# A change to a kernel

A Trainium2 kernel in raw Bass. Each change is traced through the code before it is run; then its result is given, and at the end why.

## The inputs

From the reference program:

~~~python
D_MODEL = 1024
BATCH = 1
SEQ = 256
DEPTH = 2
CHUNK = 64
QBLOCK = 128
HG_HEADS = 4
HG_DK = 128
HG_DV = 128
HG_WIDTH = HG_HEADS * HG_DK
SA_HEADS = 8
SA_DH = 64
SA_WIDTH = SA_HEADS * SA_DH
SA_LATENT = 128
IDX_HEADS = 4
IDX_DIM = 64
TOPK_MAX = 256
SB_HEADS = 8
SB_DH = 64
SB_WIDTH = SB_HEADS * SB_DH
N_BRANCH = 3
BRANCH_WIDTH = 512
D_FF = 2816
N_EXPERTS = 8
TOP_K_EXPERTS = 2
D_FF_EXPERT = 2816
N_DENSE = (DEPTH + 1) // 2
N_MOE = DEPTH // 2
PLE_DIM = 256
EPS = 1e-6
IN_SPLITS = (HG_WIDTH, HG_WIDTH, HG_HEADS * HG_DV, HG_HEADS * HG_DV,
             SA_WIDTH, SA_LATENT, IDX_HEADS * IDX_DIM, IDX_DIM, IDX_HEADS,
             SB_WIDTH, SB_WIDTH, SB_WIDTH, N_BRANCH * D_MODEL)
IN_WIDTH = sum(IN_SPLITS)
kernel_name = "hybrid_hgrn2_dsa_stickbreak_moe_block"
F32 = jnp.float32
_drawn_inputs = setup_inputs
def setup_inputs(seed: int = 0) -> dict:
    key = jax.random.key(seed)
    ks = jax.random.split(key, 24)
    D = D_MODEL
    def nrm(k, shape, fan_in):
        return jax.random.normal(k, shape, F32) * (fan_in ** -0.5)
    def gain(k, shape):
        return 1.0 + 0.02 * jax.random.normal(k, shape, F32)
    return {
        "x": jax.random.normal(ks[0], (BATCH, SEQ, D), F32),
        "p": jax.random.normal(ks[1], (DEPTH, BATCH, SEQ, PLE_DIM), F32),
        "lb_param": 0.1 * jax.random.normal(ks[2], (DEPTH, HG_WIDTH), F32),
        "norm_mix": gain(ks[3], (DEPTH, D)),
        "w_in": nrm(ks[4], (DEPTH, D, IN_WIDTH), D),
        "hg_onorm": gain(ks[5], (DEPTH, HG_DV)),
        "sa_cnorm": gain(ks[6], (DEPTH, SA_LATENT)),
        "sa_wk": nrm(ks[7], (DEPTH, SA_LATENT, SA_DH), SA_LATENT),
        "sa_wv": nrm(ks[8], (DEPTH, SA_LATENT, SA_DH), SA_LATENT),
        "w_branch": nrm(ks[9], (DEPTH, N_BRANCH, BRANCH_WIDTH, D), BRANCH_WIDTH),
        "w_out": nrm(ks[10], (DEPTH, D, D), D),
        "norm_ffn": gain(ks[11], (DEPTH, D)),
        "dense_wg": nrm(ks[12], (N_DENSE, D, D_FF), D),
        "dense_wu": nrm(ks[13], (N_DENSE, D, D_FF), D),
        "dense_wd": nrm(ks[14], (N_DENSE, D_FF, D), D_FF),
        "moe_router": nrm(ks[15], (N_MOE, D, N_EXPERTS), D),
        "moe_wg": nrm(ks[16], (N_MOE, N_EXPERTS, D, D_FF_EXPERT), D),
        "moe_wu": nrm(ks[17], (N_MOE, N_EXPERTS, D, D_FF_EXPERT), D),
        "moe_wd": nrm(ks[18], (N_MOE, N_EXPERTS, D_FF_EXPERT, D), D_FF_EXPERT),
        "norm_ple": gain(ks[19], (DEPTH, D)),
        "ple_gate": nrm(ks[20], (DEPTH, D, D), D),
        "ple_proj": nrm(ks[21], (DEPTH, PLE_DIM, D), PLE_DIM),
        "norm_final": gain(ks[22], (D,)),
    }
def setup_inputs(seed=0):
    import zlib
    import numpy as np
    out = dict(_drawn_inputs(seed))
    spreads = {}
    factors = {'lb_param': 5.36,
     'hg_onorm': 3.237,
     'sa_cnorm': 3.633,
     'norm_ple': 6.096,
     'norm_final': 2.832}
    for name, (base, spread) in spreads.items():
        noise = np.random.default_rng([zlib.crc32(name.encode()), seed]).standard_normal(out[name].shape)
        drawn = base * np.exp(spread * noise) if base else spread * noise
        out[name] = __import__('jax').numpy.asarray(drawn.astype(out[name].dtype))
    for name, factor in factors.items():
        out[name] = (out[name] * factor).astype(out[name].dtype)
    return out
~~~

## The kernel

This version passes the check below. Parts that the changes do not touch are left out, as marked.

~~~python
import concourse.bass as bass
from concourse import mybir
from contextlib import ExitStack
P = 128
SEQ, D = 256, 1024
DEPTH = 2
NT = SEQ // P
KC = D // P
WIDTH = 512
HG_H, SA_H, SB_H, DH, IDX_H = 4, 8, 8, 64, 4
TOPK = 64
FF = 2816
FS = 256
NS = FF // FS
NE = 8
Q = 32
NB = (3, 2, 3, 2, 3, 2, 3, 2)
CAPS = [Q * n for n in NB]
# ... lines 19 to 46 left out
MOE_ORDER += [("gate", 1, 0), ("gate", 1, 1), ("gate", 1, 2), ("down", 0, 0), ("gate", 1, 3), ("down", 1, 0), ("up", 1, 0),
              ("up", 1, 1), ("down", 2, 0), ("up", 1, 2), ("up", 1, 3), ("down", 3, 0)]
MOE_ORDER += [("gate", 2, 0), ("gate", 2, 1), ("gate", 2, 2), ("down", 4, 0), ("gate", 2, 3), ("down", 5, 0), ("up", 2, 0),
              ("up", 2, 1), ("up", 2, 2), ("up", 2, 3)]
MOE_ORDER += [("down", j, 0) for j in range(6, NS)]
# ... lines 52 to 63 left out
for last in range(M0 - WR, M0):
# ... lines 65 to 87 left out
def build(nc, x, p, lb_param, norm_mix, w_in, hg_onorm, sa_cnorm, sa_wk, sa_wv, w_branch, w_out,
# ... lines 89 to 94 left out
    with ctx:
        def sb(name, cols, dt=f32):
            return ctx.enter_context(nc.sbuf_tensor(name, [P, cols], dt))
        def sem(name):
            return ctx.enter_context(nc.semaphore(name))
# ... lines 100 to 115 left out
        ident, later, ones = sb("ident", P), sb("later", P), sb("ones", P)
# ... lines 117 to 125 left out
        psel = ahi[:, 4608:4864]
        biggest, spare, order = sb("biggest", 1, i32), sb("spare", 1), sb("expert_order", NE, u32)
        ps = ctx.enter_context(nc.psum_tensor("ps", [P, 8 * 512], f32))
        def bank(b, n=512, off=0):
            return ps[:, b * 512 + off:b * 512 + off + n]
# ... lines 131 to 149 left out
        T = ZHG + 4096
        def wk(off, n):
            return arena[:, off:off + n]
# ... lines 153 to 162 left out
        def u_nat(t):
            return wk(ZHG + 1024 + t * D, D)
        def onorm(layer):
            return gains[:, 6 * KC + layer:6 * KC + layer + 1]
        def gain(r, c):
            o = 2 * KC * (r % 3) + KC * (r // 3) + c
            return gains[:, o:o + 1]
# ... lines 170 to 187 left out
        hi_ready, lo_ready, gemm_done = sem("hi_ready"), sem("lo_ready"), sem("gemm_done")
        acc_out_act, acc_out_dve = sem("acc_out_act"), sem("acc_out_dve")
        squares, rstd_ready, u_ready = sem("squares"), sem("rstd_ready"), sem("u_ready")
        at_ready, at_hi, at_lo = sem("aT_ready"), sem("aT_hi"), sem("aT_lo")
        out_tile0, h_tile0 = sem("out_tile0"), sem("h_tile0_ready")
        h_half, merged_ready, down_half = sem("h_half_ready"), sem("merged_ready"), sem("down_half_done")
        ple_gate_ready, h_last, vt_psum = sem("ple_gate_ready"), sem("h_last_parts"), sem("vT_psum")
        router_landed = sem("router_landed")
        pe_step, act_step, dve_step = sem("pe_step"), sem("act_step"), sem("dve_step")
        even_heads = sem("even_heads")
        sb_sig, sb_masked = sem("sb_sig"), sem("sb_masked")
        c_squares, c_rstd, c_ready = sem("c_squares"), sem("c_rstd"), sem("c_ready")
        sa_relu, sa_neg_max, sa_exp = sem("sa_relu"), sem("sa_neg_max"), sem("sa_exp")
        hg_sig, hg_gsig, hg_gs, hg_x = sem("hg_sig"), sem("hg_gsig"), sem("hg_gs"), sem("hg_x")
        hg_ss, hg_rstd = sem("hg_ss"), sem("hg_rstd")
# ... lines 203 to 208 stand in the diff
        sel_ready, pos_done, pos_ready, total_done = (sem("sel_ready"), sem("pos_done"), sem("pos_ready"),
                                                      sem("total_done"))
        proj_done, proj_kept = sem("proj_done"), sem("proj_kept")
        last_combined, out_scaled = sem("last_combined"), [sem("out_scaled0"), sem("out_scaled1")]
        gate_tile0 = sem("gate_tile0")
        onehot, turned_out = sem("onehot"), sem("turned_places_out")
        gathered, x_act, x_dve = sem("gathered"), sem("x_out_act"), sem("x_out_dve")
        m_silu, m_ff, m_tr, m_fft = sem("moe_silu"), sem("moe_ff"), sem("moe_ffT_psum"), sem("moe_ffT")
        m_y, m_y_moved, order_ready = sem("moe_y"), sem("moe_y_moved"), sem("order_ready")
        spread, turned, combined, added = (sem("spread_places"), sem("places_turned"), sem("expert_combined"),
                                           sem("expert_added"))
        stored = sem("stored")
        o_landed, o_used, o_onehot, o_gathered, o_ct = (sem("over_landed"), sem("over_used"), sem("over_onehot"),
                                                        sem("over_gathered"), sem("over_combT"))
        o_tokens, o_up, o_silu, o_ff, o_tr = (sem("over_tokens"), sem("over_up"), sem("over_silu"), sem("over_ff"),
# ... lines 224 to 252 left out
        for j in range(1, NS):
            ORDER += [("up", j, 0), ("up", j, 1), ("down", j - 1, 0)]
        ORDER += [("down", NS - 1, 0)]
        def moe_granule(e, k):
# ... lines 257 to 261 left out
            if kind == "down":
# ... lines 263 to 266 left out
        def ff_granule(k, part, wg, wu, down):
            kind, j, q = ORDER[k]
            if kind == "down":
                return wide(down(j))
# ... lines 271 to 293 left out
        def upto(steps, layer, i):
            return layer * len(steps) + sum(s <= i for s in steps)
# ... lines 296 to 314 left out
        def up_bank(j):
            return 6 if j == 1 else 2
        def turned_bank(j):
            return 4 if j == 0 else 6 + j % 2
        LOGITS, COMB, SEL, POS = T, T + 32, T + 64, T + 96
        TOP, GAP = T + 128, T + 160
        SEL_RSTD = GAP + 52
        VO, FFTO = T + 3072, T + 4096
        SIL, FFN_, CPN, CSB, Y = T + 256, T + 512, T + 768, T + 1024, T + 1536
        SPREAD, YM = T + 256, T + 6656
        VT = T + 5120
        XG = T + 5120
        PT, PT_LO = (4096, 4096), (4096, 1536)
        sil, ff = ff_area[:, 0:768], ff_area[:, 768:1536]
        def row(e):
# ... lines 330 to 335 stand in the diff
            return slice(Q * i, Q * i + Q)
        def ffT(d, n=768, first=0):
            return ffT_area[:, 768 * (d % 2) + first:768 * (d % 2) + first + n]
        def rounds(e):
            return NB[e] - 1
        def round_no(e, d, n):
            return sum(PAIRS * rounds(f) for f in range(e)) + d * rounds(e) + n
        def sorting(first, n):
            return ffT_area[:, 1536 + first:1536 + first + n]
        def by_rank(first, e, t):
            return sorting(first + NE * t + RANK[e], 1)
        LAST_BANKS = (0, 1, 4, 5)
        PROJ_BANKS = (1, 3, 5, 7)
        def proj_sums(half, t=None):
            a = raw(PROJ_SLOT)[:, half * 1024:half * 1024 + 1024]
# ... lines 351 to 388 left out
        def _(sp):
# ... lines 390 to 462 left out
            for t in range(NT):
                sp.wait_ge(out_scaled[t], t + 1)
                sp.dma_start(out[0, t * P:(t + 1) * P, :], u_nat(t)).then_inc(stored, 16)
            sp.wait_ge(stored, 16 * NT)
        @block.gpsimd
        def _(pool):
# ... lines 469 to 473 left out
            link(pool.memset(ident[:, :], 0.0))
# ... lines 475 to 477 left out
            pool.affine_select(out=ident[:, :], in_=ident[:, :], compare_op=ALU.not_equal, fill=1.0,
# ... lines 479 to 483 left out
            def build_masks():
# ... lines 485 to 487 left out
                link(pool.tensor_copy(mf[:, 0:P], ident[:, :]))
# ... lines 489 to 538 left out
        def _(act):
            def copy(dst, src):
                return nc.scalar.activation(dst, src, ACT.Copy)
            def split_hi(ring, src, w):
                for o, v in zip(halves(whi, ring, w), halves(src, 0, w)):
                    copy(o, v).then_inc(hi_ready, 1)
# ... lines 545 to 568 left out
            def hi_of_transposes(kind, half, r=None):
                for b in range(2):
# ... lines 571 to 573 left out
                    if r is None:
                        copy(ahi[:, o:o + 512], src).then_inc(at_hi, 2)
                        continue
                    for i in range(2):
                        last = nc.scalar.activation(ahi[:, o + i * SEQ:o + (i + 1) * SEQ], src[:, i * SEQ:(i + 1) * SEQ], ACT.Copy,
                                                    scale=gain(r, 4 * half + 2 * b + i))
                    last.then_inc(at_hi, 2)
            def gate_of(layer, half):
                act.wait_ge(gemm_done, G_PLE0 + 2 * half + 3 if layer == 0 else M0 + N_MOE + 2 * half + 2)
                for t in range(NT):
                    nc.scalar.activation(wk(T + half * 1024 + t * 512, 512), bank(GATE[half] + t), ACT.Sigmoid,
                                         scale=rstd(3 * layer + 2, t)).then_inc(ple_gate_ready, 1)
            def sb_sigmoids(part, first):
                keep, beta = wk(K0 if part != 1 else K1, 1024), wk(BETA + 1024 * part, 1024)
                nc.scalar.activation(keep, bank(first, 1024), ACT.Sigmoid, scale=-SCALE).then_inc(sb_sig, 1)
                nc.scalar.activation(beta, bank(first, 1024), ACT.Sigmoid, scale=SCALE).then_inc(sb_sig, 1)
            def exps(layer, part):
                heads, n, off, col = SA_PARTS[part]
                act.wait_ge(sa_neg_max, 3 * layer + part + 1)
                for i in range(heads):
                    v = wk(PB + off + i * n, n)
                    last = nc.scalar.activation(v, v, ACT.Exp, bias=nmx[:, col + i:col + i + 1], scale=SCALE,
                                                accum_out=sums[:, col + i:col + i + 1])
                last.then_inc(sa_exp, 1)
            def mixer(layer, i):
                if i <= 21 and i != 13 or i >= 31:
                    act.wait_ge(pe_step, layer * N_STEPS + i + 1)
                if i == 0:
                    act.wait_ge(pool_consts, 5)
                    copy(wk(QT, 1024), bank(4, 1024)).then_inc(act_step, 1)
# ... lines 604 to 607 left out
                elif i in (4, 6, 8):
# ... lines 609 to 611 left out
                    copy(wk(dst, 1024), bank(first, 1024)).then_inc(act_step, 1)
                elif i == 5:
                    copy(wk(IQT, 512), bank(4))
                    copy(wk(IKT, 256), bank(5, 256)).then_inc(act_step, 1)
# ... lines 616 to 625 left out
                elif i == 10:
                    copy(ahi[:, 2048:3072], bank(4, 1024)).then_inc(act_step, 1)
                elif i == 11:
                    copy(wk(SQT, 1024), bank(6, 1024)).then_inc(act_step, 1)
                elif i == 12:
                    copy(wk(KT2, 512), bank(6)).then_inc(act_step, 1)
                elif i == 14:
                    exps(layer, 0)
                elif i in (16, 17, 18):
                    copy(wk((PT0, PT1[0], PT1[1])[i - 16], 1024), bank((4, 6, 4)[i - 16], 1024)).then_inc(act_step, 1)
                    if i == 16:
                        exps(layer, 2)
                elif i in (19, 20):
                    copy(sa_out(ahi, i - 19), sa_sum(i - 19)).then_inc(act_step, 1)
                elif i == 21:
                    nc.scalar.activation(wk(HF, 1024), bank(4, 1024), ACT.Sigmoid).then_inc(hg_sig, 1)
                    nc.scalar.activation(wk(HK, 1024), bank(4, 1024), ACT.Sigmoid, scale=-1.0).then_inc(hg_sig, 1)
                    copy(wk(HQ, 1024), bank(6, 1024)).then_inc(act_step, 1)
# ... lines 644 to 647 left out
                elif i == 32:
                    nc.scalar.activation(ahi[:, 4096:5120], bank(4, 1024), ACT.Copy, scale=onorm(layer)).then_inc(act_step, 1)
            def ffT_out(e, d, n):
                act.wait_ge(m_tr, round_no(e, d, n + 1))
                w = 384 if NB[e] == 3 or d == PAIRS - 1 else 512
                copy(ffT(d, w, 384 * n), bank(6, w)).then_inc(m_fft, 1)
# ... lines 654 to 657 left out
            for layer in range(DEPTH):
                base = layer * L1
                if layer == 0:
                    act.wait_ge(pool_consts, 2)
                    copy(lbt[:, 12:13], ident[:, 0:1])
# ... lines 663 to 671 left out
                for g in range(G_OUT):
                    if g in SLICE_DONE:
# ... lines 674 to 678 left out
                        if s == 5:
                            for t in range(NT):
                                last = nc.scalar.activation(zs(s, t), bank(b + t), ACT.Silu, scale=rstd(3 * layer, t))
                            last.then_inc(acc_out_act, 1)
                        elif s < 9:
                            nc.scalar.activation(zs(s, 0, SLICES[s][1]), bank(b, SLICES[s][1]), ACT.Copy,
                                                 scale=rstd(3 * layer, 0)).then_inc(acc_out_act, 1)
                        else:
# ... lines 687 to 691 left out
                            for t in range(NT):
                                last = nc.scalar.activation(zs(s, 0, 1024)[:, t * 512:(t + 1) * 512], bank(b + t), ACT.Sigmoid,
                                                            scale=rstd(3 * layer, t))
# ... lines 695 to 716 left out
                def hi_of_p():
                    act.wait_ge(pt_ready, layer + 1)
                    copy(ahi[:, PT[layer]:PT[layer] + 512], bank(6 + layer)).then_inc(pt_hi, 1)
                def vt_out(c, first=0, n=SEQ):
                    nc.scalar.activation(wk(VT + c * SEQ + first, n), bank(4 + c // 2, n, (c % 2) * SEQ + first), ACT.Copy,
                                         scale=gain(4, c)).then_inc(vt_act, 1)
# ... lines 723 to 747 left out
                if layer == 0:
                    for k, (kind, j, q) in enumerate(ORDER):
                        if kind == "up" and q == 1:
                            act.wait_ge(gemm_done, base + G_FF + k + 1)
                            if j == 0:
                                act.wait_ge(rstd_ready, 2)
                            if j == 3:
                                load_layer_consts(1)
                            for t in range(NT):
                                nc.scalar.activation(wk(DSIL + t * FS, FS), bank(up_bank(j) + t, FS), ACT.Silu,
                                                     scale=rstd(1, t)).then_inc(d_silu, 1)
                        i = turned_with(kind, j, q)
                        if i is not None:
                            act.wait_ge(d_tr, i + 1)
                            o = 2048 + 512 * (i % 2)
                            copy(ahi[:, o:o + 512], bank(turned_bank(i))).then_inc(d_thi, 1)
# ... lines 764 to 771 stand in the diff
                        last = nc.scalar.activation(wk(GAP + 10 + 2 * i, 2), wk(GAP, 2), ACT.Sigmoid, scale=sign)
                    last.then_inc(gap_exp, 1)
                    act.wait_ge(gathered, 1)
                    x_out(0, 6)
                    nc.scalar.activation(spare[:, :], ident[:, 0:1], ACT.Silu)
                    act.wait_ge(rstd_ready, 5)
                    for t in range(NT):
                        nc.scalar.activation(u_nat(t), h[:, t * D:(t + 1) * D], ACT.Copy, scale=rstd(4, t)).then_inc(v_nat, 1)
                    for e in range(NE):
                        q = e % 2
                        for k, (kind, j, part) in enumerate(MOE_ORDER):
                            n = M0 + e * PER_E + k
                            if kind == "gate" and part < rounds(e) and j > 0:
                                ffT_out(e, j - 1, part)
                            if kind == "gate" and part == 3:
                                act.wait_ge(gemm_done, n + 1)
                                nc.scalar.activation(sil[:, 0:row(e)], bank(0, row(e)), ACT.Silu).then_inc(m_silu, 1)
                            if kind == "down" and j in (7, 8)[0:rounds(e)]:
                                ffT_out(e, PAIRS - 1, j - 7)
                            if k == PER_E - 1:
# ... lines 792 to 794 left out
                                if NB[e] == 3:
                                    copy(wk(YM, 768)[0:96], bank(2, 768)[0:96]).then_inc(m_y, 1)
                                else:
                                    copy(wk(YM, 512), bank(2)).then_inc(m_y, 1)
                            if e == NE - 1 and K_PROJ <= k < K_PROJ + AHEAD:
                                convert(M0 + N_MOE + k - K_PROJ)
                            if e == NE - 1 and k == K_PROJ + 2:
                                act.wait_ge(gemm_done, M0 + LAST_IN_PROJ_SLOT + 1)
                                for i in range(2 * NT):
                                    act.wait_ge(proj_done, i // NT + 1)
                                    copy(proj_sums(i // NT, i % NT), bank(PROJ_BANKS[i])).then_inc(proj_kept, 1)
                                act.wait_ge(gemm_done, M0 + LAST_IN_ROWS_SLOT + 1)
                                load_gain_row(norm_final)
                            if kind == "down" and j == 4:
                                act.wait_ge(turned, e + 1)
                                rows = slice(0, 96 if NB[e] == 3 else P)
                                copy(turned_area[rows, :], bank(7, NT * P)[rows]).then_inc(turned_out, 1)
                            if kind == "down" and j == 5 and e == NE - 1:
# ... lines 813 to 818 stand in the diff
                            act.wait_ge(o_up, u + 1)
                            nc.scalar.activation(wk(SIL, FS), bank(0, FS), ACT.Silu).then_inc(o_silu, 1)
                        act.wait_ge(o_added, 2 * NE * NT)
                first = base + G_PLE0 if layer == 0 else M0 + N_MOE
                r = 3 * layer + 2
                if layer == 1:
                    convert(first + 1)
                hi_of_transposes("ple", 0, r)
                hi_of_transposes("ple", 1, r)
                if layer == 1:
                    convert(first + 2)
                norm_squares(h_half, h_ready(layer, "ffn", 1))
                convert(first + WR)
                convert(first + 1 + WR)
                act.wait_ge(rstd_ready, r + 1)
# ... lines 834 to 840 left out
                else:
                    for half in range(2):
                        for t in range(NT):
                            if half == 1:
                                act.wait_ge(*((gate_tile0, 1) if t == 0 else (gemm_done, first + 4)))
                                nc.scalar.activation(wk(T + 1024 + t * 512, 512), bank(GATE[1] + t), ACT.Sigmoid,
                                                     scale=rstd(3 * layer + 2, t)).then_inc(ple_gate_ready, 1)
# ... lines 848 to 853 left out
            nc.scalar.activation(u_nat(1)[:, 512:D], u_nat(1)[:, 512:D], ACT.Copy, scale=rstd(3 * DEPTH, 1)).then_inc(out_scaled[1], 1)
        @block.vector
        def _(dve):
# ... lines 857 to 874 left out
            def lo_of_transposes(kind, half, r=None):
                for b in range(2):
# ... lines 877 to 882 left out
                    for i in range(2):
                        a = slice(o + i * SEQ, o + (i + 1) * SEQ)
                        last = V.scalar_tensor_tensor(out=alo[:, a], in0=src[:, i * SEQ:(i + 1) * SEQ],
                                                      scalar=gain(r, 4 * half + 2 * b + i), in1=ahi[:, a].bitcast(f32),
# ... lines 887 to 1078 left out
            for layer in range(DEPTH):
# ... lines 1080 to 1148 left out
                if layer == 0:
# ... lines 1150 to 1153 left out
                    for k, (kind, j, q) in enumerate(ORDER):
# ... lines 1155 to 1162 left out
                        if kind == "down" and j == NS - 1:
# ... lines 1164 to 1171 left out
                else:
# ... lines 1173 to 1179 left out
                    def vt_out(t):
                        dve.wait_ge(vt_psum, 3 + t)
                        for c in range(6, 8):
                            V.tensor_scalar(wk(VT + c * SEQ + t * P, P), bank(4 + c // 2, P, (c % 2) * SEQ + t * P), gain(4, c), None,
# ... lines 1184 to 1213 left out
                    def place_by_rank(e):
                        for t in range(NT):
                            V.tensor_scalar(psel[:, t * P:(t + 1) * P], slots_iota[:, :], by_rank(POS_R, e, t),
                                            by_rank(SEL_R, e, t), ALU.is_equal, ALU.mult).then_inc(onehot, 1)
                    def place_tokens(e, done, weighted=False):
                        for t in range(NT):
                            V.tensor_scalar(psel[:, t * P:(t + 1) * P], slots_iota[:, :], col(POS + 16 * t, e),
# ... lines 1221 to 1228 left out
                    def sort_experts():
# ... lines 1230 to 1238 left out
                        for e in range(NE):
                            last = V.memset(sorting(CAP_R + RANK[e], 1), float(CAPS[e]))
# ... lines 1241 to 1256 left out
                    def spread_places(e):
                        for t in range(NT):
                            n, times = (96, 1) if NB[e] == 3 else (64, 2)
# ... lines 1260 to 1263 left out
                    def move_fourth(e, n):
# ... lines 1265 to 1267 left out
                        for b in range(3):
                            last = V.tensor_copy(wk(YM + 768, 256)[tile_rows(b)], bank(2, 256, 256 * b)[tile_rows(3)])
# ... lines 1270 to 1274 left out
                    def add_last_expert():
# ... lines 1276 to 1281 left out
                        with overflow(dve):
# ... lines 1283 to 1288 left out
                            with dve.Fori(0, 2) as lap:
# ... lines 1290 to 1298 left out
                                                    bank(6, 1024).rearrange("p (c s) -> p c s", c=KC),
                                                    gains[:, 3 * KC:4 * KC].unsqueeze(2).broadcast_to([P, KC, P]), ALU.mult)\
                                        .then_inc(o_tokens, 1)
                                    with dve.Fori(0, NS) as j:
                                        dve.wait_ge(o_silu, e * NS + j + 1)
                                        V.tensor_tensor(wk(FFN_, FS), wk(SIL, FS), bank(0, FS, FS), ALU.mult).then_inc(o_ff, 1)
                                        dve.wait_ge(o_tr, e * NS + j + 1)
                                        V.tensor_copy(wk(FFTO, 256), bank(4, 256)).then_inc(o_fft, 1)
                                        dve.wait_ge(o_used, e * (3 * NS + 1) + j * 3 + 4)
                                        V.tensor_tensor(wk(Y, 1024), wk(Y, 1024), bank(2, 1024), ALU.add).then_inc(o_y, 1)
                                        dve.wait_ge(o_y, e * NS + j + 1)
                                    for t in range(NT):
                                        dve.wait_ge(o_combined, e * 2 + t + 1)
                                        add_to_h(h[:, t * D:(t + 1) * D], bank(6, 1024)).then_inc(o_added, 1)
                                    dve.wait_ge(o_added, e * 2 + 2)
# ... lines 1314 to 1321 stand in the diff
                    dve.wait_ge(total_done, 1)
                    sort_experts()
                    for e in range(NE):
                        q = e % 2
                        for k, (kind, j, part) in enumerate(MOE_ORDER):
                            n = M0 + e * PER_E + k
                            if e > 0 and k in (2, 5):
                                add_expert(e - 1, k // 3)
                            if kind == "up" and part == 3:
                                dve.wait_ge(m_silu, e * PAIRS + j + 1)
                                dve.wait_ge(gemm_done, n + 1)
                                V.tensor_tensor(ff[:, 0:row(e)], sil[:, 0:row(e)], bank(4, row(e)), ALU.mult).then_inc(m_ff, 1)
                            if e == NE - 1 and K_PROJ <= k < K_PROJ + AHEAD:
                                convert(M0 + N_MOE + k - K_PROJ)
                            if e == NE - 1 and k == PER_E - 1:
                                add_last_expert()
                            if kind == "down" and j == 1 and e + 1 < NE:
                                dve.wait_ge(gathered, 2 * (e + 1))
                                place_by_rank(e + 1)
                            if kind == "down" and j == 2 and e == 0:
                                dve.wait_ge(gap_exp, 1)
                                for i, o in enumerate((one, two)):
                                    w = by_tile(GAP + 10 + 2 * i, 1, 1).broadcast_to([P, NT, NE])
                                    last = V.tensor_tensor(o, o, w, ALU.mult)
                                link(last)
                                link(V.tensor_tensor(by_tile(COMB, 8, 16), one, two, ALU.add))
                                for i, o in enumerate((ranked(ONE_R), ranked(TWO_R))):
                                    w = by_tile(GAP + 10 + 2 * i, 1, 1).broadcast_to([P, NT, NE])
                                    last = V.tensor_tensor(o, o, w, ALU.mult)
                                link(last)
                                link(V.tensor_tensor(sorting(COMB_R, 2 * NE), sorting(ONE_R, 2 * NE), sorting(TWO_R, 2 * NE), ALU.add))
                            if kind == "down" and j == 3:
                                if e > 0:
                                    dve.wait_ge(turned, e)
                                spread_places(e)
                            if kind == "down" and j == 5 and e == NE - 1:
# ... lines 1358 to 1363 stand in the diff
                first = base + G_PLE0 if layer == 0 else M0 + N_MOE
                r = 3 * layer + 2
                lo_of_transposes("ple", 0, r)
                if layer == 1:
                    convert(first + 1)
                lo_of_transposes("ple", 1, r)
                if layer == 1:
                    convert(first + 2)
                convert(first + WR)
                convert(first + 1 + WR)
                def gated(half, t=None):
                    n, o = (1024, half * 1024) if t is None else (512, half * 1024 + t * 512)
                    if layer == 0:
                        dve.wait_ge(gemm_done, first + 1)
# ... lines 1378 to 1393 left out
                else:
                    convert(first + 2 + WR)
                    dve.wait_ge(gain_row_landed, 16)
                    for half in range(2):
                        for t in range(NT):
# ... lines 1399 to 1401 left out
                            V.scalar_tensor_tensor(out=u_nat(t)[:, o], in0=h[:, t * D + half * 512:t * D + half * 512 + 512],
# ... lines 1403 to 1406 left out
            V.tensor_scalar(u_nat(0), u_nat(0), rstd(3 * DEPTH, 0), None, ALU.mult).then_inc(out_scaled[0], 1)
            dve.wait_ge(rstd_ready, 3 * DEPTH + 2)
            V.tensor_scalar(u_nat(1)[:, 0:512], u_nat(1)[:, 0:512], rstd(3 * DEPTH, 1), None, ALU.mult).then_inc(out_scaled[1], 1)
        @block.tensor
        def _(pe):
# ... lines 1412 to 1460 left out
            def transpose_half(kind, half, src):
                for b in range(2):
                    for c in range(2):
                        for t in range(NT):
                            last = TE.transpose(bank(T_BANKS[kind][half] + b, P, c * SEQ + t * P), src(4 * half + 2 * b + c, t),
                                                ident[:, :])
# ... lines 1467 to 1497 left out
            def transpose_blocks(src, n, first):
                for k in range(n):
                    last = TE.transpose(bank(first, P, k * P), wk(src + k * P, P), ident[:, :])
                return last
            def mixer(layer, i):
                if i == 0:
                    pe.wait_ge(acc_out_act, upto(ACT_OUT, layer, 1))
                    pe.wait_ge(acc_out_dve, upto(DVE_OUT, layer, 1))
                    for s in range(2):
                        for c in range(4):
                            for t in range(NT):
                                last = TE.transpose(bank(4 + 2 * s, P, c * SEQ + t * P),
                                                    zs(s, t)[:, c * P:(c + 1) * P], ident[:, :])
# ... lines 1511 to 1525 left out
                elif i == 5:
# ... lines 1527 to 1529 left out
                    for t in range(NT):
                        for c in range(2):
                            TE.transpose(bank(4, P, c * SEQ + t * P), zs(2, t)[:, P * (c + 1):P * (c + 2)], ident[:, :])
                        for r in range(2):
                            last = TE.matmul(bank(5, P, t * P)[head_rows(r)], zs(2, t)[:, 384:448], ident[:, :],
# ... lines 1535 to 1558 left out
                elif i == 11:
# ... lines 1560 to 1564 left out
                    for t in range(NT):
                        for c in range(4):
                            TE.transpose(bank(6, P, c * SEQ + t * P), zs(4, t)[:, c * P:(c + 1) * P], ident[:, :])
                        last = TE.transpose(bank(4, P, t * P), zs(2, t)[:, 0:P], ident[:, :])
# ... lines 1569 to 1604 left out
                elif i == 21:
# ... lines 1606 to 1609 left out
                    for s, first in ((6, 4), (5, 6)):
                        for c in range(HG_H):
                            for t in range(NT):
                                last = TE.transpose(bank(first, P, c * SEQ + t * P),
                                                    zs(s, t)[:, c * P:(c + 1) * P], ident[:, :])
# ... lines 1615 to 1647 left out
                elif i == 32:
                    after_dve(layer, 31)
                    for k in range(HG_H):
                        for t in range(NT):
                            last = TE.transpose(bank(4, P, k * SEQ + t * P), wk(HGS + t * 512 + k * P, P), ident[:, :])
                last.then_inc(pe_step, 1)
            def keep_busy(n, b=5):
                for _ in range(n):
                    TE.transpose(bank(b, P), ident[:, :], ident[:, :])
            def keep_dense(n, b=0):
                for _ in range(n):
                    TE.matmul(bank(b, P), ident[:, :], ident[:, :], start=True, stop=True)
# ... lines 1660 to 1663 left out
            TE.transpose(bank(4, 2 * KC), gain_rows[0:2 * KC, :], ident[0:2 * KC, 0:2 * KC]).then_inc(gains_turned, 1)
# ... lines 1665 to 1669 left out
            TE.transpose(bank(4, rows, 64), gain_rows[0:rows, :], ident[0:rows, 0:rows]).then_inc(gains_turned, 1)
            for layer in range(DEPTH):
# ... lines 1672 to 1702 left out
                def turn_p():
                    pe.wait_ge(p_landed, 16 * (layer + 1))
                    for c in range(2):
                        for t in range(NT):
                            last = TE.transpose(bank(6 + layer, P, c * SEQ + t * P),
                                                wk(PNAT + t * PLE + c * P, P), ident[:, :])
# ... lines 1709 to 1714 left out
                def turn_tile(t):
                    for b in range(2):
                        for c in range(2):
                            o = t * D + (4 + 2 * b + c) * P
                            last = TE.transpose(bank(T_BANKS["moe"][1] + b, P, c * SEQ + t * P), h[:, o:o + P], ident[:, :])
# ... lines 1720 to 1759 left out
                if layer == 0:
# ... lines 1761 to 1764 left out
                    def turn_ff(i):
# ... lines 1766 to 1768 left out
                        for c in range(2):
                            for t in range(NT):
                                last = TE.transpose(bank(turned_bank(i), P, c * SEQ + t * P),
                                                    wk(DFF + t * FS + c * P, P), ident[:, :])
# ... lines 1773 to 1795 left out
                else:
# ... lines 1797 to 1801 left out
                    pe.wait_ge(vt_act, 8)
                    pe.wait_ge(vt_dve, 4)
                    router_products(1, range(4, 8)).then_inc(router_done, 1)
                    keep_dense(4)
                    pe.wait_ge(sel_ready, 2)
                    s0, s1 = wk(SEL, NE), wk(SEL + 16, NE)
                    both = wk(SEL, 32).rearrange("p (t k) -> p t k", k=16)[:, :, 0:NE]
                    TE.matmul(bank(1, 2 * NE).rearrange("p (t k) -> p t k", k=NE), later[:, :], both, start=True, stop=False)
                    TE.matmul(bank(1, NE, 8), ones[:, :], s0, start=False, stop=True).then_inc(pos_done, 1)
                    TE.matmul(bank(4, NE), ones[:, :], s0, start=True, stop=False)
                    TE.matmul(bank(4, NE), ones[:, :], s1, start=False, stop=True).then_inc(total_done, 1)
                    keep_dense(3)
                    def gather_rank(e, half, b=7):
                        for c in range(4):
                            for t in range(NT):
# ... lines 1817 to 1822 stand in the diff
                            if t == 0:
                                last.then_inc(begun, 1)
                        last.then_inc(done, 1)
                    def turn_places(e):
                        n = 96 if NB[e] == 3 else P
                        for t in range(NT):
                            last = TE.transpose(bank(7, P, t * P)[0:n], wk(SPREAD + t * P, n), ident[:, :])
                        last.then_inc(turned, 1)
                    def combine(e, t, banks):
                        for half in range(2):
                            rows = slice(0, 96) if NB[e] == 3 else slice(64 * half, 64 * half + 64)
                            y = wk(YM + 512 * half, 512) if NB[e] == 3 else wk(YM, 512)
                            last = TE.matmul(bank(banks[half]), turned_area[rows, t * P:t * P + P], y[rows], start=True, stop=True)
                        return last
                    def narrow_products(e, first, tokens, weights, width, start, stop):
                        long, short = width // 2, width // 4
                        def one(i, b, o, at, n, start):
                            return TE.matmul(o[tile_rows(i)], tokens(b), weights[:, at:at + n], start=start, stop=stop,
                                             skip_group_check=True)
                        if NB[e] == 2:
# ... lines 1843 to 1852 left out
                    def up_granule(e, n, part, first, width):
                        pe.wait_ge(*landed_when(n))
                        for c in range(2):
                            x = tokens_x(e, 2 * part + c, CAPS[e])
                            last = narrow_products(e, first, lambda b: x[:, b * Q:b * Q + Q], piece_of(n, c)[:, 0:width],
                                                   width, part == 0 and c == 0, part == 3 and c == 1)
                        last.then_inc(gemm_done, 1)
                    def ffT_block(e, j, c, b):
                        at, whole = 2 * (j % 4) + c, 4 if j < 8 else 3
                        if NB[e] == 2:
                            col = P * (at % whole) + 64 * (at // whole) + Q * b
                        else:
                            col = P * at + Q * b if at < 6 else P * (2 * b + at - 6) + 3 * Q
                        return ffT(j // 4, Q, col)
# ... lines 1867 to 1877 left out
                    def transpose_ff(e, d, round):
# ... lines 1879 to 1884 left out
                        tokens, fourth = ident[:, 0:96], ident[:, 96:P]
                        if NB[e] == 2:
                            for r in range(4 if d < PAIRS - 1 else 3):
                                last = TE.transpose(o[r], ff[:, r * P:(r + 1) * P], ident[:, :])
                        elif d < PAIRS - 1:
                            for r in range(3):
                                last = TE.transpose(o[r], ff[:, (3 * round + r) * P:(3 * round + r + 1) * P], ident[:, :])
# ... lines 1892 to 1894 left out
                        else:
                            TE.matmul(o[0][:, 0:96], ff[:, 512:512 + P], tokens, start=True, stop=True)
                            TE.matmul(o[1][0:64, 0:96], ff[:, 640:704], tokens, start=True, stop=True)
                            for b, y in enumerate((0, 192, 512)):
                                TE.matmul(o[1][64:P, b * Q:b * Q + Q], ff[:, y:y + 64], fourth, start=True, stop=True)
                            for b, y in enumerate((0, 192, 512)):
                                last = TE.matmul(o[2][:, b * Q:b * Q + Q], ff[:, y + 64:y + 192], fourth, start=True, stop=True)
                        last.then_inc(m_tr, 1)
                    pe.wait_ge(onehot, 2)
                    for half in range(2):
                        for c in range(4):
                            for t in range(NT):
                                o = t * D + (4 * half + c) * P
                                last = TE.matmul(bank(6 + half, CAPS[0], c * CAPS[0]), h[:, o:o + P], wk(SPREAD + t * P, CAPS[0]),
                                                 start=t == 0, stop=t == 1)
                        last.then_inc(gathered, 1)
                    for e in range(NE):
                        q = e % 2
                        for k, (kind, j, part) in enumerate(MOE_ORDER):
                            n = M0 + e * PER_E + k
                            if kind != "down":
                                if kind == "gate" and j == 0 and part in (0, 2):
                                    pe.wait_ge((x_act, x_dve)[part // 2], e + 1)
# ... lines 1918 to 1922 left out
                                if e > 0 and k in (1, 4):
                                    t = k // 3
                                    if t == 0:
                                        pe.wait_ge(m_y, e)
                                        if NB[e - 1] == 3:
                                            pe.wait_ge(m_y_moved, sum(n == 3 for n in NB[:e]))
# ... lines 1929 to 1940 left out
                            d = j // 4
                            pe.wait_ge(m_fft, round_no(e, d, 1 if j == 8 else rounds(e)))
                            if j == 0 and e > 0:
                                pe.wait_ge(added, NT * e)
                            down_granule(e, n, j)
                            if j in (6, 7)[0:rounds(e)]:
                                transpose_ff(e, PAIRS - 1, j - 6)
                            if j == 4:
                                pe.wait_ge(spread, e + 1)
                                turn_places(e)
                            if j == 5 and e == NE - 1:
                                pe.wait_ge(turned_out, NE)
                                turn_p()
                            if j in (6, 7) and e + 1 < NE:
                                if j == 6:
# ... lines 1956 to 1964 stand in the diff
                    combine(NE - 1, 1, LAST_BANKS[2:4]).then_inc(last_combined, 1)
                    with overflow(pe):
                        with pe.Fori(0, 2) as lap, pe.Fori(0, NE) as ex:
                            e = lap * NE + ex
                            pe.wait_ge(o_onehot, e * 4 + 4)
                            comb_transposed(o_ct, o_used)
                            pe.wait_ge(v_nat, NT)
                            for half in range(2):
                                for c in range(4):
                                    for t in range(NT):
                                        last = TE.matmul(bank(6 + half, P, c * P), u_nat(t)[:, (4 * half + c) * P:(4 * half + c + 1) * P],
                                                         psel[:, t * P:(t + 1) * P].bitcast(f32), start=t == 0, stop=t == 1)
                                last.then_inc(o_gathered, 1)
                            with pe.Fori(0, NS) as j:
                                pe.wait_ge(o_tokens, e * 2 + 2)
# ... lines 1980 to 1990 left out
                                for c in range(2):
                                    last = TE.transpose(bank(4, P, c * P), wk(FFN_ + c * P, P), ident[:, :])
# ... lines 1993 to 2059 left out
~~~

## The check

Each version is built for the chip and then run in the instruction-level simulator with its race detector on. The run must end, and the outputs must be finite and agree with the reference within bounds. A version can fail by a data race, a semaphore race, a deadlock, NaN or inf, wrong values, a read of memory that it has not written, or a refusal by the build. The simulator fills memory that was never written with NaN and refuses most reads of bytes that still belong to an earlier tile. The race detector takes semaphore waits and drains, with what follows from them, as order. Queue order serves between TensorE's matmuls and transposes, except in the row-tile case below; on another engine it does not order a compute instruction's write after an earlier compute instruction's read, whatever the distance. It also counts as data races, when nothing orders them, two engines on one PSUM bank and 32-partition quadrant, reads included; two matmuls from different row tiles of one tiling mode into one bank and quadrant; and two Pool instructions in which different Q7 cores both read or both write the same 16 partitions, the cores being counted from each operand's start partition. A wait on an engine's compute instruction covers its earlier compute instructions. Most reads of SBUF or PSUM bytes last written under another tensor's name are refused, padding included.

## Change 1, to the kernel above

~~~diff
--- before.py
+++ after.py
@@ -203,6 +203,7 @@
         d_silu, d_ff, d_tr, d_thi, d_tlo = (sem("dense_silu"), sem("dense_ff"), sem("dense_ffT"),
                                             sem("dense_ffT_hi"), sem("dense_ffT_lo"))
         pt_ready, pt_hi, pt_lo = sem("pT_ready"), sem("pT_hi"), sem("pT_lo")
+        x_kept = sem("gathered_rows_kept")
         vt_act, vt_dve = sem("vT_act"), sem("vT_dve")
         v_nat = sem("v_natural")
         router_done, gap, gap_exp = sem("router_done"), sem("gap"), sem("gap_exp")
@@ -330,6 +331,8 @@
             return 768 if NB[e] == 3 else 512
         def tokens_x(e, chunk, n):
             return wk(XG + (e % 2) * 768 + chunk * CAPS[e], n)
+        def x_natural(e):
+            return wk(XG + (e % 2) * 768, 512)
         def x_half_of(e, half):
             return tokens_x(e, 4 * half, 4 * CAPS[e])
         def tile_rows(i):
@@ -764,8 +767,9 @@
                         convert(base + G_FF + k + WR)
                 else:
                     def x_out(e, b):
+                        pitch = CAPS[e] if NB[e] == 3 else P
                         for c in range(4):
-                            last = nc.scalar.activation(tokens_x(e, c, CAPS[e]), bank(b, CAPS[e], c * CAPS[e]), ACT.Copy, scale=gain(4, c))
+                            last = nc.scalar.activation(tokens_x(e, c, CAPS[e]), bank(b, CAPS[e], c * pitch), ACT.Copy, scale=gain(4, c))
                         last.then_inc(x_act, 1)
                     act.wait_ge(gap, 1)
                     for i, sign in enumerate((-1.0, 1.0)):
@@ -813,6 +817,12 @@
                                 hi_of_p()
                             if kind == "down" and j == 6 and e + 1 < NE:
                                 act.wait_ge(gathered, 2 * e + 3)
+                                if NB[e + 1] == 3:
+                                    x_out(e + 1, 7)
+                                else:
+                                    copy(x_natural(e + 1), bank(7)).then_inc(x_kept, 1)
+                            if kind == "down" and j == 7 and e + 1 < NE and NB[e + 1] == 2:
+                                act.wait_ge(gathered, 2 * e + 4)
                                 x_out(e + 1, 7)
                     with overflow(act):
                         with act.Fori(0, 2 * NE * NS) as u:
@@ -1314,8 +1324,9 @@
                                 move_on(sorting(COUNT, NE))
                     def x_out(e):
                         gains_of = gains[:, 2 * KC + KC + 4:2 * KC + KC + 8]
-                        V.tensor_tensor(x_half_of(e, 1).rearrange("p (c s) -> p c s", c=4),
-                                        bank(7, 4 * CAPS[e]).rearrange("p (c s) -> p c s", c=4),
+                        x = bank(7, 4 * CAPS[e]).rearrange("p (c s) -> p c s", c=4) if NB[e] == 3 else \
+                            bank(7).rearrange("p (c s) -> p c s", c=4)[:, :, 64:P]
+                        V.tensor_tensor(x_half_of(e, 1).rearrange("p (c s) -> p c s", c=4), x,
                                         gains_of.unsqueeze(2).broadcast_to([P, 4, CAPS[e]]), ALU.mult).then_inc(x_dve, 1)
                     dve.wait_ge(gathered, 2)
                     x_out(0)
@@ -1358,6 +1369,8 @@
                                 lo_of_p()
                             if kind == "down" and j == 7 and e + 1 < NE:
                                 dve.wait_ge(gathered, 2 * e + 4)
+                                if NB[e + 1] == 2:
+                                    dve.wait_ge(x_act, e + 2)
                                 x_out(e + 1)
                             if k == PER_E - 1 and NB[e] == 3:
                                 move_fourth(e, n)
@@ -1817,6 +1830,17 @@
                                 last = TE.matmul(bank(b, CAPS[e], c * CAPS[e]), u_nat(t)[:, (4 * half + c) * P:(4 * half + c + 1) * P],
                                                  psel[:, t * P:t * P + CAPS[e]].bitcast(f32), start=t == 0, stop=t == 1)
                         last.then_inc(gathered, 1)
+                    def gather_rows(e):
+                        for t in range(NT):
+                            for i in range(4):
+                                last = TE.matmul(bank(7)[tile_rows(i)], psel[:, t * P + Q * (i % 2):t * P + Q * (i % 2) + Q].bitcast(f32),
+                                                 u_nat(t)[:, i // 2 * 512:i // 2 * 512 + 512], start=t == 0, stop=t == 1,
+                                                 skip_group_check=True)
+                        last.then_inc(gathered, 1)
+                    def turn_rows(e):
+                        for c in range(4):
+                            last = TE.transpose(bank(7, P, c * P), x_natural(e)[:, c * P:c * P + P], ident[:, :])
+                        last.then_inc(gathered, 1)
                     def comb_transposed(done, begun):
                         for t in range(NT):
                             last = TE.transpose(bank(5, P, t * P), wk(CPN + t * P, P), ident[:, :])
@@ -1956,9 +1980,14 @@
                                     pe.wait_ge(v_nat, NT)
                                     pe.wait_ge(onehot, 2 * e + 4)
                                     pe.wait_ge(turned_out, e + 1)
+                                elif NB[e + 1] == 3:
+                                    pe.wait_ge(x_act, e + 2)
                                 else:
-                                    pe.wait_ge(x_act, e + 2)
-                                gather_rank(e + 1, j - 6)
+                                    pe.wait_ge(x_kept, sum(n == 2 for n in NB[:e + 2]))
+                                if NB[e + 1] == 3:
+                                    gather_rank(e + 1, j - 6)
+                                else:
+                                    (gather_rows if j == 6 else turn_rows)(e + 1)
                     pe.wait_ge(m_y, NE)
                     pe.wait_ge(proj_kept, 2 * NT)
                     combine(NE - 1, 0, LAST_BANKS[0:2]).then_inc(last_combined, 1)
~~~

### Trace

**Step 1. Inventory, in the diff's order.**
- A new semaphore, `x_kept`.
- `x_natural(e)`: 512 columns at `XG + (e % 2) * 768` of the arena.
- ACT's `x_out` gets `pitch`: 96 for three-block experts, 128 for two-block ones. It reads bank `b` and increments `x_act`.
- ACT at down j=6: `x_out(e + 1, 7)` for NB 3, otherwise a copy of all of bank 7 with `x_kept`. At down j=7, for NB 2, a wait on `gathered` and then `x_out`.
- DVE's `x_out`: for NB 2 it reads columns 64 to 127 of each 128-column block of bank 7.
- DVE at j=7: for NB 2, an extra wait `x_act >= e + 2`.
- PE: `gather_rows` and `turn_rows`, both into bank 7, each with one `gathered` increment.
- PE at j=6 and 7: a choice of waits and of which helper runs.

**Step 2. Shapes and addresses.** `NB` is 3,2,3,2,..., so a two-block expert is always odd and CAPS is 64. `x_natural(1)` is XG+768 to XG+1280. `tokens_x(1, c, 64)` for c = 0..7 is XG+768+64c, which is the same 512 columns. Even experts take 8·96 = 768 columns, XG to XG+768, so there is no overlap. XG is T+5120, so the odd region ends at T+6400, below `YM = T + 6656`. The new view reaches no column that the old odd tiles did not.

**Step 3. Does `gather_rows` produce what `turn_rows` needs?** The output is `bank(7)[tile_rows(i)]`, with lhsT `psel[:, t * P + Q * (i % 2): ...]` of 128×32 and rhs `u_nat(t)[:, i // 2 * 512: ...]` of 128×512.
- i=0: slots 0-31, model columns 0-511, on partitions 0-31.
- i=1: slots 32-63, same columns, on partitions 32-63.
- i=2 and 3: slots 0-31 and 32-63, columns 512-1023, on partitions 64-127.

All 128 partitions and 512 columns are written. `turn_rows`, block c, puts `x_natural[p, 128c+d]` at [d, 128c+p]. Columns 128c..+63 are chunk c, and columns 128c+64..+127 are chunk c+4.

ACT reads `bank(b, 64, c * 128)` into chunk c with `gain(4, c)`, which is column 3·KC+c. DVE reads the 64:128 part into chunks 4 to 7 with gains 3·KC+4 to 3·KC+7. For c=3, ACT takes 384-447 and DVE 448-511. Values agree on both paths. For e+1 even the pitch is 96 and the old reads stand.

**Step 4. Can the accumulation flags destroy one another?** Order is t=0, i=0..3 with `start`, then t=1, i=0..3 without. Four groups are open in one bank at once. The Trainium skill's PSUM page says that a first matmul clears bits only in the quadrants it writes, ⌈M/32⌉·32 partitions, and that groups in different quadrants of a bank are independent. Here M=32 at 0, 32, 64 and 96, each group in its own quadrant. Each t=1 matmul finds its bits set and adds. K is 128 throughout, so the matmuls differ by column tile and not by row tile; different column tiles may use one bank. The transposes in `turn_rows` do not accumulate, so their clearing of bits costs nothing.

**Step 5. Operand legality.** Stationary and moving are both fp32 (`.bitcast(f32)`, as the existing gather uses on psel), N=512 fills one bank, and output starts are multiples of 32. DVE's `tensor_tensor` has one PSUM input; its stepped shape is [128, 4, 64] against the output [128, 4, 64] and the broadcast [P, 4, 64]. ACT's copy runs PSUM to SBUF, fp32. The total number of semaphores cannot be formed from the printed lines.

**Step 6. Do the counts line up?** `gathered` is 2 after expert 0. For e=0: `gather_rows(1)` makes 3 (ACT waits 2e+3 = 3) and `turn_rows(1)` makes 4 (ACT and DVE wait 4). For e=3, e+1=4: `gather_rank` makes 9 and 10, waits 9 and 10. For e=6: 15 and 16. `x_kept`: e=0 counts NB[:2], 1; e=2 gives 2; e=6 gives 4, and ACT increments it once for each of experts 1, 3, 5, 7. `x_act` is 1 after `x_out(0, 6)` and e+2 after expert e+1, once per expert on either path. PE's gate wait `e + 1` stays satisfiable.

**Step 7. Bank 7, every handover for e=0.** ACT's read of turned places comes first; PE waits `turned_out, e + 1` before `gather_rows`. ACT's copy waits gathered 3. PE waits `x_kept` 1 before `turn_rows`. ACT waits gathered 4, and DVE waits gathered 4 and then `x_act` 2, so two readers never share the bank. Without that last wait they would collide, reads included.

Who writes bank 7 next? If `combine` at k=1 does, it comes after PE's `x_act, e + 1` wait at k=0, covering ACT's later read. Its banks and some of its lines are left out, but for a three-block predecessor PE also waits `m_y_moved`, which follows DVE's `x_out` in DVE's stream; which instruction increments it is in left-out lines. The next `turn_places` waits `spread`, signalled by DVE after its `x_out`. DVE's new position is no less ordered than its old one.

**Step 8. The arena region is written three times. Is each ordered?** ACT's copy now covers chunks 4 to 7, which DVE wrote for expert e-1. PE read them after waiting `x_dve` and later raised gathered to 2e+3, so ACT's wait follows both. For e=0 the old bytes are VT columns; PE waited `vt_act` and `vt_dve` and finished the router products before that gather. ACT's `x_out` then overwrites columns 0-255 and DVE columns 256-511 while the transposes may still be reading? Both wait gathered 2e+4, set by the last transpose, and the TensorE page says matmuls complete in program order. ACT's copy before ACT's overwrite is ordered through `x_kept` and `turn_rows`. DVE's overwrite of ACT's bytes follows the same chain.

**Step 9. psel.** DVE rewrites it for e+2 after `gathered, 2 * (e + 1)` evaluated at the next e, i.e. 2e+4, after `gather_rows`. `place_by_rank` fills all 128 columns per t; columns 0 to 63 are read.

**Step 10. Can the engines wait in a ring?** e even, so rounds = 2. ACT at j=7 first runs `ffT_out(e, PAIRS - 1, 0)`, fed by PE's `transpose_ff` at j=6, and only then waits gathered 2e+4. PE at j=7 runs its down granule, `transpose_ff` round 1 (whose waits are left out; a wait for round 0's evacuation is met by that `ffT_out`), waits `x_kept` from ACT's j=6, and turns. PE's j=8 `m_fft` wait needs the last pair at most as far as `round_no(e, d, 1)`, also raised before ACT blocks. DVE waits ACT, and ACT's j=6 and j=7 parts need only PE. The chain ends.

**Step 11. Weighing.** No fault was found in layout, counts, accumulation or order. The riskiest new access is DVE's read of bank 7 beside ACT's read of the same bank; `dve.wait_ge(x_act, e + 2)` closes it. Next is the overwrite of `x_natural` in place, closed by `act.wait_ge(gathered, 2 * e + 4)`. What remains open is only in left-out lines, such as the semaphore total. The forecast is that the version passes.

Verdict before the run: it passes the check (chance of passing: 90 in 100).

### Result

The version passed the check. It also gave the right result on a Trainium2 chip.

## Why change 1 passed

A near version failed with a data race:

~~~text
PsumBankConflict: PSUM bank conflict (core 0): Activation READ(ps) and the earlier DVE READ(ps) both use PSUM bank 7, partitions 0-31, and nothing orders them: the earlier instruction is DVE instruction #731 and engine Activation is only synchronized with DVE instructions through #730.
Prior Instruction I-5421 : DVE TensorTensor wait:S[gathered]>=4 out=[dt.float32@arena_set+24576:[[26880, 128], [1, 256]]] in=[dt.float32@ps_set+3648:[[4096, 128], [128, 4], [1, 64]], dt.float32@gains_set+28:[[50, 128], [1, 4], [0, 64]]] op=AluOpType.mult  update:S[x_out_dve]++1
[cut]
~~~

From that version to this one:

~~~diff
--- before.py
+++ after.py
@@ -1370,4 +1370,6 @@
                             if kind == "down" and j == 7 and e + 1 < NE:
                                 dve.wait_ge(gathered, 2 * e + 4)
+                                if NB[e + 1] == 2:
+                                    dve.wait_ge(x_act, e + 2)
                                 x_out(e + 1)
                             if k == PER_E - 1 and NB[e] == 3:
~~~

The riskiest place is bank 7 after `turn_rows`. For a two-block expert one set of four transposes holds both halves of the gathered rows: ACT reads the first 64 columns of each 128-column block through `x_out(e + 1, 7)`, and DVE reads `[:, :, 64:P]`. Both engines are released by the same count, `gathered, 2 * e + 4`, so nothing in that wait separates them. The columns are disjoint, but the check counts two engines on one bank and quadrant, two reads included.

What holds is `dve.wait_ge(x_act, e + 2)` under `if NB[e + 1] == 2`. `x_act` is 1 after expert 0 and reaches `e + 2` only when ACT's last copy out of bank 7 for expert e+1 completes, so DVE reads afterwards.

The near version lacks those two lines, and its run names the pair: an Activation read and DVE's TensorTensor, which waits only on `gathered>=4`, the value for e = 0. Its input `ps_set+3648` is 7·512 + 64, DVE's half of bank 7. The rule is stated in the check and in the message; the Trainium skill's PSUM page agrees, reporting that ScalarE and VectorE reads of one bank and quadrant raise `PSUM_COLLISION` even at disjoint columns. The near version on a chip: not run.

The trace in hindsight. The forecast was right. Step 7 decided it: it found the two readers of bank 7 and named the `x_act` wait that parts them, adding that without it they would collide, as the near version's run shows.

Recounted: `gathered` 3 and 4 for expert 1, 15 and 16 for expert 7; `x_kept` 1, 2 and 4 at e = 0, 2 and 6; odd region T+5888 to T+6400.

Step 5's open semaphore total is settled by the build. Step 7's `combine` after DVE's read rested partly on left-out lines, namely its banks and the increment of `m_y_moved`; step 10 rested on the unprinted waits in `transpose_ff`. The pass settles both for the checker, and the chip run gave the right result.

To carry over. When a change puts data for two evacuating engines into one PSUM bank and quadrant that a single semaphore count releases, check that one reader also waits for the other's completion, since disjoint columns in the same bank and quadrant do not separate them.
